# A change to a kernel

A Trainium2 kernel in raw Bass. Each change is traced through the code before it is run; then its result is given, and at the end why.

## The inputs

From the reference program:

~~~python
D_MODEL = 1024
BATCH = 1
SEQ = 256
DEPTH = 1
GRID_W = 64
CTX_LEN = 256
HEAD_DIM = 128
N_Q_HEADS = 8
N_KV_HEADS = 2
Q_PER_KV = N_Q_HEADS // N_KV_HEADS
Q_BLOCK = 128
ROPE_THETA = 10000.0
GLA_HEADS = 4
GLA_DK = D_MODEL // (2 * GLA_HEADS)
GLA_DV = D_MODEL // GLA_HEADS
GLA_GATE_RANK = 16
GLA_GATE_NORM = 16.0
GLA_CHUNK = 64
D_FF = 4 * D_MODEL
EPS = 1e-6
IN_SIZES = (
    N_KV_HEADS * HEAD_DIM,
    N_KV_HEADS * HEAD_DIM,
    GLA_HEADS * GLA_DK,
    GLA_HEADS * GLA_DV,
    GLA_GATE_RANK,
    GLA_GATE_RANK,
    N_Q_HEADS * HEAD_DIM,
    GLA_HEADS * GLA_DK,
    GLA_HEADS * GLA_DV,
    D_MODEL,
    D_MODEL,
)
N_CTX_GROUPS = 6
D_IN = int(sum(IN_SIZES))
IN_OFFSETS = tuple(int(o) for o in np.cumsum(IN_SIZES)[:-1])
CTX_COLS = int(sum(IN_SIZES[:N_CTX_GROUPS]))
N_MIXERS = 2
MLSTM_HEADS = 4
MLSTM_DK = 128
MLSTM_DV = D_MODEL // MLSTM_HEADS
MLSTM_CHUNK = 128
QK_WIDTH = MLSTM_HEADS * MLSTM_DK
V_WIDTH = MLSTM_HEADS * MLSTM_DV
PLE_DIM = 256
def setup_inputs(seed=0):
    out = dict(first_inputs(seed))
    for name, value in second_inputs(seed + 1).items():
        if name != "x":
            out[name + "_2"] = value
    return out
def setup_inputs(seed=0):
    import zlib
    import numpy as np
    out = dict(_drawn_inputs(seed))
    spreads = {}
    factors = {'norm1': 8.0,
     'q_norm': 39.29,
     'k_norm': 37.984,
     'b_gk_fwd': 8.0,
     'w_gk_bwd': 2.804,
     'b_gk_bwd': 8.0,
     'gla_norm': 22.524,
     'norm2': 17.589,
     'norm_ple_2': 200.0,
     'ple_gate_b_2': 200.0,
     'norm_mix_2': 44.96,
     'norm_mlp_2': 8.0,
     'mlstm_head_norm_2': 64.0,
     'p_2': 8.0,
     'mlstm_b_gates_2': 4.643,
     'ple_w_2': 8.0,
     'ple_gate_w_2': 8.0}
    for name, (base, spread) in spreads.items():
        noise = np.random.default_rng([zlib.crc32(name.encode()), seed]).standard_normal(out[name].shape)
        drawn = base * np.exp(spread * noise) if base else spread * noise
        out[name] = jnp.asarray(drawn.astype(out[name].dtype))
    for name, factor in factors.items():
        out[name] = (out[name] * factor).astype(out[name].dtype)
    return out
~~~

## The kernel

This version passes the check below. Parts that the changes do not touch are left out, as marked.

~~~python
from contextlib import ExitStack
import concourse.bass as bass
from concourse import mybir
import numpy as np
F32 = mybir.dt.float32
F32R = mybir.dt.float32r
U8 = mybir.dt.uint8
I32 = mybir.dt.int32
NO_SIGN = 0x7FFFFFFF
ALU = mybir.AluOpType
ACT = mybir.ActivationFunctionType
AX = mybir.AxisListType.X
P = 128
# ... lines 14 to 16 left out
TT = T // P
NC = 512
RAW = 4
EPS = 1e-6
# ... lines 21 to 25 left out
QK_SCALE = float(HD) ** -0.5
GATE_NORM = 16.0
# ... lines 28 to 33 left out
MIXER1 = ["gk", "gq", "kv", "gv0", "gv1", "aq0", "aq1", "ga0", "go0", "go1", "ga1", "wba0", "wba1", "gg0", "gg1",
          "wbg0", "wbg1", "wo0", "wo1"]
# ... lines 36 to 75 left out
class Plan:
# ... lines 77 to 84 left out
    def woven(self, n, side=(), ada=None):
        parts = [(g, q) for g in range(len(group_kinds(n))) for q in range(pieces(n, g))]
        rounds, cuts, sums = (((0, 3, 6, 9), (1, 4, 7, 10), ()) if len(parts) == 16 else
                              ((0, 2, 3, 5), (1, 3, 4, 6), ()) if ada is None else
                              ((0, 1, 2, 3), (1, 2, 3, 4), (4, 5, 6, 7)))
        after = SPLIT[SPLIT_AT[n] + 1]
        done = 0
        for i, (g, q) in enumerate(parts):
            self.steps.append(("mm", n, g, q))
            if i in rounds:
                self.steps.append(("round", after, rounds.index(i)))
            upto = (i + 1) * len(side) // len(parts)
            for s in side[done:upto]:
                self.steps += s if isinstance(s, list) else [s] if s else []
            done = upto
            if i in cuts:
                self.steps.append(("cut", after, cuts.index(i)))
            if i in sums:
                self.steps.append(("ada", ada, sums.index(i)))
            if q == pieces(n, g) - 1:
                self.steps.append(("evac", n, g))
                if g == 0:
                    for m in self.sums:
                        self.steps += [("mm", m, 0, 0), ("evac", m, 0)]
                    self.sums = []
        if ada is not None:
            self.sums = [f"ada{ada}"]
# ... lines 112 to 160 left out
def mixer1_plan():
# ... lines 162 to 168 left out
                ("turn", "n1", (2, 3)), ("mm", "gq", 0, 2), ("mm", "gq", 0, 3), ("evac", "gq", 0)])
    p.steps += p.group("gk", 2) + [("evac", "gk", 2), ("prepare",), ("mm", "gk", 3, 0), ("ada", 6, 0), ("mm", "gk", 3, 1),
                                   ("ada", 6, 1), ("mm", "gk", 3, 2), ("ada", 6, 2), ("mm", "gk", 3, 3), ("evac", "gk", 3),
                                   ("ada", 6, 3)]
    p.steps += [("mm", "lr", 0, 0), ("round", "kv", 0), ("cut", "kv", 0), ("evac", "lr", 0), ("round", "kv", 1),
                ("cut", "kv", 1), ("mm", "gq", 1, 0), ("gate", 0), ("round", "kv", 2), ("mm", "gq", 1, 1), ("log_decay", 0),
                ("cut", "kv", 2), ("round", "kv", 3), ("mm", "gq", 1, 2), ("cut", "kv", 3), ("mm", "gq", 1, 3),
                ("evac", "gq", 1)]
    p.sums = ["ada6"]
    lv, att = level_steps(), [("att", i) for i in range(N_ATT + 3)]
    parts = len(lv) / 7
    a, b, c = (round(parts * i) for i in (2, 4, 6))
    p.woven("kv", lv[:a])
    p.woven("gv0", lv[a:b])
    p.woven("gv1", lv[b:c])
    k, q = ([("rope", x, i) for i in range(5)] for x in "kq")
    p.woven("aq0", lv[c:] + [k[0], k[1]])
    gs = [("gstate", j) for j in range(6)]
    p.woven("aq1", [gs[0], k[2], gs[1], k[3], gs[2], k[4], gs[3], q[0]])
    p.woven("ga0", [gs[4], q[1], gs[5], None, q[2], ("qkturn", 0), q[3]])
    p.woven("go0", [None, att[0], ("qkturn", 1), att[1], None] + att[2:6], ada=7)
    p.woven("go1", att[6:14], ada=8)
    out = out_steps()
    p.woven("ga1", att[14:] + [("gosilu",), ("sigmoid", "ga0"), ("explog",), ("gomul",)], ada=9)
    p.woven("wba0", out[:9], ada=4)
    p.woven("wba1", [("sigmoid", "ga1"), ("explog",)] + out[9:18], ada=5)
    p.woven("gg0", out[18:] + [("merge", "gla", h, 5) for h in range(2)])
    p.woven("gg1", [("merge", "gla", h, 5) for h in range(2, 4)] + [("sigmoid", "gg0")], ada=10)
    p.sums = []
    p.steps += [("sigmoid", "gg1"), ("explog",)]
# ... lines 199 to 205 stand in the diff
def mixer2_plan():
    last = lambda j, t: ("last", "a", j, t)
    p = Plan([("round", "mq", 0), ("cut", "mq", 0), ("round", "mq", 1), ("cut", "mq", 1), ("round", "mq", 2),
              ("round", "mq", 3), last(0, 0), last(0, 1), last(1, 0), ("turn", "n3", (0, 1)), ("added", "a", 1, 0),
              last(1, 1), ("cut", "mq", 2)])
    a, b, c, d = ([("mhead", x, h) for h in range(GH)] for x in "abcd")
    sq = [("msq", h) for h in range(GH)]
    m = [{i: ("merge", "mix", h, i) for i in range(2, 6)} for h in range(GH)]
    gates = lambda i: ("mgates", i)
    p.steps += [("mm", "mq", 0, 0), ("mm", "mq", 0, 1), ("turn", "n3", (2, 3)), ("cut", "mq", 3), ("round", "mk", 0), ("mm", "mq", 1, 0),
                ("mm", "mq", 1, 1), ("norm", "n3"), ("round", "mk", 1), ("cut", "mk", 0), ("mm", "mq", 0, 2),
                ("cut", "mk", 1), ("mm", "mq", 0, 3), ("evac", "mq", 0), gates(0), ("mm", "mq", 1, 2), ("round", "mk", 2),
                ("cut", "mk", 2), ("round", "mk", 3), ("cut", "mk", 3), gates("t"), ("mm", "mq", 1, 3), ("evac", "mq", 1)]
    p.woven("mk", [None, gates(1), None, gates(2), None, None, None, gates(3)])
    p.woven("mv0", [None, a[0], None, None, b[0], a[1], None, None])
    p.woven("mo0", [c[0], [d[0], b[1]], None, sq[0], a[2], c[1], d[1], sq[1]])
    p.woven("mv1", [b[2], ("mnorm", 0), ("sigmoid", "mo0"), ("explog",), m[0][2], a[3], m[0][3], m[1][2], m[0][4],
                    m[1][3], m[1][4]])
    p.woven("mo1", [m[0][5], c[2], d[2], b[3], sq[2], c[3], d[3], m[1][5], sq[3]])
    o, e = "wmo0", "wmo1"
    half = lambda i: [("round", e, i), ("cut", e, i)]
    p.steps += [("mm", o, 0, 0), ("mnorm", 1), half(0)[0], ("mm", o, 1, 0), ("sigmoid", "mo1"), half(0)[1],
                ("explog",), m[2][2], m[3][2], half(1)[0], ("mm", o, 0, 1), ("mm", o, 1, 1), half(1)[1],
                ("mm", e, 0, 0), m[2][3], m[2][4], ("mm", e, 1, 0), m[3][3], m[3][4], m[2][5], ("mm", e, 0, 1), m[3][5],
                ("mm", e, 1, 1)]
    p.steps += half(2) + half(3)
    p.steps += [("mm", o, 0, 2), ("mm", o, 0, 3), ("evac", o, 0), ("mm", o, 1, 2), ("mm", o, 1, 3), ("evac", o, 1),
                ("round", "bu0", 0), ("cut", "bu0", 0), ("round", "bu0", 1), ("mm", e, 0, 2), ("mm", e, 0, 3),
                ("evac", e, 0), ("turn", "n4", (0, 1)), ("cut", "bu0", 1), ("mm", e, 1, 2), ("mm", e, 1, 3), ("evac", e, 1)]
    return p.steps
# ... lines 236 to 249 left out
DVE_READS = ("wba0", "wba1", "wbg0", "wbg1", "wo0", "wo1", "wmo0", "wmo1", "pg0", "pg1", "ada6", "ada7",
# ... lines 251 to 253 left out
    _e = "dve" if _k[0] in DVE_READS else "act"
    EVAC[_k] = (_e, 1 + sum(e == _e for e, _ in EVAC.values()))
ADA_ORDER = [s[1] for s in PLAN1 if s[0] == "ada" and s[2] == 0] + [11]
CUTS1 = [("pw", s[1]) if s[0] == "pcut" else (s[1] if s[0] == "cut" else f"ada{s[1]}", s[2])
         for s in PLAN1 if s[0] in ("cut", "ada", "pcut")]
CUTS = list(CUTS1)
for _n in SPLIT[SPLIT_AT["au1"]:]:
    CUTS += [("ada11", j) for j in range(4) if _n == "ad7"] + [(_n, j) for j in range(UNITS_OF[_n])]
UNIT = {u: i for i, u in enumerate(CUTS)}
UNIT_AT = {n: UNIT[n, 0] for n, j in CUTS}
N_UNITS = len(CUTS)
TURNS = ["n0", "n1", "n2", "n3", "n4", "n5"]
TURN_AT = {n: i for i, n in enumerate(TURNS)}
SHIFTED = ("n0", "n1", "n2")
BLOCKS = [(n, b) for n in ("n0", "n1") for b in range(4)]
BLOCKS += [(n, b) for n in TURNS[2:] for b in range(4)]
BLOCK_AT = {k: i for i, k in enumerate(BLOCKS)}
Y_AT, _y = {}, [0, 0]
for _n, _b in BLOCKS:
    _e = 1 if _n in SHIFTED and _b % 2 else 0
    _y[_e] += 1
    Y_AT[_n, _b] = (_e, _y[_e])
HEADS_OF = {x: [f"{x}{h}" for h in range(GH)] for x in ("gla", "mix")}
STAT_AT = {n: i for i, n in enumerate(["n0", "n1", "k", "q"] + HEADS_OF["gla"] + ["n2", "n3", "mix0", "mix1"]
                                      + ["n4", "n5"])}
MERGED = {"gla": 0, "mix": GH}
SIGMOIDS = ["ga0", "ga1", "gg0", "gg1", "mo0", "mo1"]
SQ_AT = {n: i for i, n in enumerate(["n0", "n1", "n2", "n3", "n4", "n5"])}
RES_AT = {"n2": 0, "n3": 4, "n4": 8, "n5": 12, "out": 16}
PIECES = [(t, j) for j in range(2) for t in range(TT)]
OUT_PIECES = [(t, j) for t in range(TT) for j in range(2)]
# ... lines 285 to 290 stand in the diff
N_FIRST, N_PARAMS = 3, 9
def build(nc, a, out):
    with ExitStack() as ctx:
        def sb(name, shape, dt=F32):
            return ctx.enter_context(nc.sbuf_tensor(name, shape, dt))
        def sem(name):
            return ctx.enter_context(nc.semaphore(name))
        raw = sb("raw", [P, RAW, 2, NC])
        w_hi = sb("w_hi", [P, 2, 8, NC], F32R)
        w_lo = sb("w_lo", [P, 2, 8, NC], F32R)
        act_hi = sb("act_hi", [P, KC, 2 * T], F32R)
        act_lo = sb("act_lo", [P, KC, 2 * T], F32R)
        small_hi = sb("small_hi", [P, 512], F32R)
        small_lo = sb("small_lo", [P, 768], F32R)
        pick = sb("pick", [P, 16])
        pick_r = sb("pick_r", [P, GH], F32R)
        small = sb("small", [P, 512])
        res = sb("res", [P, TT, D])
        arena = sb("arena", [P, 16, 1024])
        rows = sb("rows", [P, 2, D])
        cols = sb("cols", [P, N_COLS])
        mods = sb("mods", [P, 48, 2])
        gains = sb("gains", [P, 3, KC])
        rope = sb("rope", [P, TT, 2, HD])
        consts = sb("consts", [P, 6, P])
        lvl_mask = sb("lvl_mask", [P, N_LVL - 1, P], U8)
        stat = sb("stat", [P, 8, 16])
        mg = sb("mg", [P, 10, 16])
        gate_row = sb("gate_row", [P, 16])
        silu_c = sb("silu_c", [P, KC, 2])
# ... lines 321 to 433 left out
        group_done = sem("group_done")
        evac_act, evac_dve = sem("evac_act"), sem("evac_dve")
        dve_chain, act_chain = sem("dve_chain"), sem("act_chain")
        silu_sig, silu_ready, mods_ready = sem("silu_sig"), sem("silu_ready"), sem("mods_ready")
        row_out, row_turned = sem("row_out"), sem("row_turned")
        ada_sum_done = sem("ada_sum_done")
        gain_ready = sem("gain_ready")
        sq_act, var_ready, guess_ready = sem("sq_act"), sem("var_ready"), sem("guess_ready")
        norm_ready = sem("norm_ready")
        turned, turn_y_dve, turn_y_act, turn_hi, turn_done = (
            sem("turned"), sem("turn_y_dve"), sem("turn_y_act"), sem("turn_hi"), sem("turn_done"))
        roped, qkt_done, qkt_act, qkt_dve = (sem(n) for n in ("roped", "qkt_done", "qkt_act", "qkt_dve"))
        q_sq = sem("q_sq")
        score_done, nmax_ready, exp_done, prob_ready = (
            sem("score_done"), sem("nmax_ready"), sem("exp_done"), sem("prob_ready"))
        pt_done, pt_evac, ot_done, ot_hi, ot_lo = (
            sem("pt_done"), sem("pt_evac"), sem("ot_done"), sem("ot_hi"), sem("ot_lo"))
        go_sig, gomul_done, sig_ready = sem("go_sig"), sem("gomul_done"), sem("sig_ready")
        gs_mm, gs_ln, gs_g, gs_cum, gs_exp, gs_kd, gs_out, gs_copy = (
            sem(n) for n in ("gs_mm", "gs_ln", "gs_g", "gs_cum", "gs_exp", "gs_kd", "gs_out", "gs_copy"))
        gx_mm, gx_ln, gx_g, gx_scan, gx_eq, gx_qin = (
            sem(n) for n in ("gx_mm", "gx_ln", "gx_g", "gx_scan", "gx_eq", "gx_qin"))
        lv_arg, lv_exp, lv_z, lv_mm, lv_put = (sem(n) for n in ("lv_arg", "lv_exp", "lv_z", "lv_mm", "lv_put"))
        gout_done, gout_evac = sem("gout_done"), sem("gout_evac")
        head_sq, head_ready, head_turned, head_y, head_hi, head_lo = (
            sem(n) for n in ("head_sq", "head_ready", "head_turned", "head_y", "head_hi", "head_lo"))
        y_ready, y_turned, y_hi, y_lo = sem("y_ready"), sem("y_turned"), sem("y_hi"), sem("y_lo")
        res_ready = sem("res_ready")
        hid_done, relu_done, hsq_done, hhi_done, hlo_done = (
            sem(n) for n in ("hid_done", "relu_done", "hsq_done", "hhi_done", "hlo_done"))
# ... lines 464 to 469 stand in the diff
                             "mg_mt", "mg_md", "mg_em"))
        pick_ready, mg_hi, mg_lo, mh_bc, mh_arg, mh_exp, mh_s, mh_sd, mh_num, mh_out = (
            sem(n) for n in ("pick_ready", "mg_hi", "mg_lo", "mh_bc", "mh_arg", "mh_exp", "mh_s", "mh_sd", "mh_num", "mh_out"))
        pg_sig = sem("pg_sig")
        out_dve, out_act, stored = sem("out_dve"), sem("out_act"), sem("stored")
        sq_out, out_scale, x_gained = sem("sq_out"), sem("out_scale"), sem("x_gained")
        block = ctx.enter_context(nc.Block())
        def wait_cut(eng, u):
            eng.wait_ge(unit_cut, u + 1)
        def wait_block(eng, name, b):
            e, count = Y_AT[name, b]
            eng.wait_ge(turn_y_act if e else turn_y_dve, count)
        def gain_shift(name):
            return {"n0": (gains[:, 0], mods[:, 0:KC, 0]), "n1": (gains[:, 1], mods[:, 0:KC, 1]),
                    "n2": (gains[:, 2], mods[:, 24:32, 0])}[name]
        def wait_landed(eng, round_, slot):
            eng.wait_ge(raw_in[slot], 16 * round_ + 16)
        def wait_used(eng, n):
            if n[1] == "u":
                eng.wait_ge(hid_done, UP0[n[0]] + 2 * int(n[2:]) + 2)
            elif n[1] == "d":
                eng.wait_ge(down_done, (FF_STEPS - 1) * "ab".index(n[0]) + int(n[2:]) + 1)
            else:
                last = len(group_kinds(n)) - 1
                eng.wait_ge(group_done, GROUP_AT[n, last] + 1)
        @block.sync
        def _(sp):
            stream = a["stream"]
            for p in range(EARLY_UNITS):
                if p >= 9:
                    sp.wait_ge(strips_done, p - 8)
                sp.dma_start(early_unit(p), a["early"][p]).then_inc(ada_in[p], 16)
                if p == 7:
                    for u in (0, 1):
                        sp.dma_start(raw[:, u], stream[u]).then_inc(raw_in[u], 16)
            for u in (2, 3):
                sp.wait_ge(strips_done, u + 6)
                sp.dma_start(raw[:, u], stream[u]).then_inc(raw_in[u], 16)
            sp.dma_start(ctx_in, a["ctx"].rearrange("a (t p) n -> p (a t) n", p=P)).then_inc(ctx_loaded, 16)
            first = RAW
            rounds = (N_UNITS - first) // RAW
            with sp.Fori(0, rounds) as i:
                for s in range(RAW):
                    wait_cut(sp, RAW * i + (first - RAW + s))
                    sp.dma_start(raw[:, s], stream[RAW * i + (first + s)]).then_inc(raw_in[s], 16)
            for u in range(first + rounds * RAW, N_UNITS):
                wait_cut(sp, u - RAW)
                sp.dma_start(raw[:, u % RAW], stream[u]).then_inc(raw_in[u % RAW], 16)
            for t in range(TT):
                sp.wait_ge(out_dve, t + 1)
                sp.dma_start(out[0, t * P:(t + 1) * P, 0:NC], x_out[:, t, 0:NC]).then_inc(stored, 16)
            sp.wait_ge(stored, 32 * TT)
        @block.gpsimd
        def _(pool):
            def cuts(tiles):
                for n in tiles:
                    if CUTS[UNIT_AT[n] - 1][0] not in POOL_CUTS:
                        wait_cut(pool, UNIT_AT[n] - 1)
                    for j in range(UNITS_OF[n]):
                        u, at = UNIT_AT[n] + j, slice(2 * j, 2 * j + 2)
                        pool.wait_ge(hi_done, SUNIT_AT[n] + j + 1)
                        pool.tensor_tensor(w_lo[:, SPLIT_AT[n] % 2, at], raw[:, u % RAW],
                                           w_hi[:, SPLIT_AT[n] % 2, at].bitcast(F32), ALU.subtract).then_inc(unit_cut, 1)
            wait_cut(pool, UNIT_AT["gk"] + 3)
            pool.wait_ge(strips_done, EARLY_UNITS)
            pool.dma_start(consts[:, 1:6], a["consts"][:, 1:6]).then_inc(params_in, 16)
            for target, name in ((small[:, 0:384], "small"), (wgk, "wgk"), (rope[:, :, :, :], "rope"),
                                 (mask_in, "lvl_mask"), (lr_x[4 * RANK:4 * RANK + 1, :], "ones_row")):
                pool.dma_start(target, a[name]).then_inc(params_in, 16)
# ... lines 539 to 549 stand in the diff
            pool.dma_start(fin_row, a["norm_final"].partition_broadcast(P)).then_inc(late_in, 16)
            pool.dma_start(bias_row, a["ple_b"].partition_broadcast(P)).then_inc(late_in, 16)
            pool.wait_ge(late_in, 32)
            pool.wait_ge(res_ready, RES_AT["out"] + 2)
            pool.tensor_tensor(x_out[:, 0, NC:D], res[:, 0, NC:D], fin_row[:, NC:D], ALU.mult).then_inc(x_gained, 1)
        @block.tensor
        def _(pe):
            def product(o, w, x, x_cols, n_cols, start, stop, feature_major=False, shared=False):
                wh, wl = w[0][:, n_cols], w[1][:, n_cols]
                xh, xl = x[0][:, x_cols], x[1][:, x_cols]
                pairs = ((xl, wh), (xh, wh), (xh, wl))
                for m, (xs, ws) in enumerate(pairs):
                    left, right = (ws, xs) if feature_major else (xs, ws)
                    last = pe.matmul(o, left, right, start=start and m == 0, stop=stop and m == 2,
                                     skip_group_check=shared)
                return last
            def keep_awake(bank, n, columns=NC):
                moving = consts[:, 0:4, :].rearrange("p m n -> p (m n)")[:, 0:columns]
                for _ in range(n):
                    pe.matmul(bank[:, 0:columns], ident, moving, start=True, stop=True)
            def chunk(n, k):
                ts = SPLIT_AT[n] % 2
                return (w_hi[:, ts, k], w_lo[:, ts, k])
            def acts(k):
                return (act_hi[:, k], act_lo[:, k])
            def ada_fin(o, tile):
                pe.wait_ge(ada_sum_done, ADA_ORDER.index(tile) + 1)
                return pe.matmul(o[:, :], ones, ada_sum, start=True, stop=True)
            def mm(n, g, q):
                kind, which = group_kinds(n)[g]
# ... lines 580 to 625 left out
                elif kind == "a":
                    for k in (2 * q, 2 * q + 1):
                        if g == 0 and k % 2 == 0:
                            wait_chunks(k)
                        if n == "wo0" and k % 4 == 0:
# ... lines 631 to 655 left out
            def turn(name, quarters=range(4)):
                i = TURN_AT[name]
                source = res if name in SCALED_LATER else x_norm2 if name == "n2" else x_norm
                if name == "n3" and quarters[0] == 0:
                    pe.wait_ge(relu_done, UP0["b"])
                for b in quarters:
# ... lines 662 to 667 left out
                    elif b < TT or name == "n2":
# ... lines 669 to 944 left out
            def m_head(part, h):
                if part == "a":
# ... lines 947 to 957 left out
                    head = pick_r[0:GH, h:h + 1].broadcast_to([GH, P])
# ... lines 959 to 1020 left out
            for step in PLAN1 + [("mlp", "a")] + PLAN2 + [("mlp", "b")] + PLAN3:
# ... lines 1022 to 1048 left out
                elif kind == "mlp":
                    mlp(step[1], {"a": "n2", "b": "n4"}[step[1]])
# ... lines 1051 to 1055 left out
        def _(act):
# ... lines 1057 to 1077 left out
            def evac(n, g):
# ... lines 1079 to 1091 left out
                scale = 1.0
# ... lines 1093 to 1100 left out
                elif n in ("gk", "gq", "mq", "mk"):
                    o = {"gk": gk_x, "gq": gq_x, "mq": mq_t, "mk": mk_t}[n][:, 2 * which:2 * which + 2, :]
                    i = pair_view
                    scale = QK_SCALE if n == "gq" else 1.0
                elif n in ("gv0", "gv1"):
                    if (n, g) == ("gv0", 0):
                        act.wait_ge(masks_ready, 1)
                    o = gv[:, which, int(n[2]) * NC:(int(n[2]) + 1) * NC]
                elif n == "kv":
                    o = kv[:, which, :]
                elif n in ("ga0", "ga1", "gg0", "gg1"):
                    if n == "gg0" and which == 0:
                        act.wait_ge(gomul_done, 1)
                    if n == "ga0" and which == 0:
                        act.wait_ge(gs_kd, GH)
                    o = gate_of(n)[:, which, :]
                elif n == "pw":
                    t, j = which
                    o = pw_out[:, t, j * NC:(j + 1) * NC]
                else:
                    target = {"aq": q_in, "go": go_x, "mo": mo}.get(n[:2])
                    if n[0] == "m":
                        act.wait_ge(mr_ready, 1)
                        scale = stat[:, 2, which:which + 1]
                    if n[:2] == "mv":
                        h = 2 * int(n[2])
                        o, i = mv[:, which, h:h + 2, 0:DV], bank[:, :].rearrange("p (h e) -> p h e", h=2)
                    else:
                        o = target[:, which, int(n[2]) * NC:(int(n[2]) + 1) * NC]
                act.activation(o, i, ACT.Copy, scale=scale).then_inc(evac_act, 1)
            def square_sum(name, source):
                i = SQ_AT[name]
                if i > 0:
                    act.wait_ge(var_ready, STAT_AT[name])
                for n, (t, j) in enumerate(PIECES):
# ... lines 1136 to 1146 stand in the diff
                act.activation(stat[:, 6, s], stat[:, 3, s], ACT.Exp, scale=-0.5).then_inc(guess_ready, 1)
            def square_out(i):
                t, j = OUT_PIECES[i]
                if i == 0:
                    act.wait_ge(var_ready, STAT_AT["n5"] + 1)
                for p, (lo, hi) in enumerate(OUT_HALVES[i]):
                    act.wait_ge(res_ready, RES_AT["out"] + i + p + 1)
                    c = 2 * t + j + p
                    act.activation(junk[:, i % 2 * NC + lo:i % 2 * NC + hi], res[:, t, j * NC + lo:j * NC + hi],
                                   ACT.Square, accum_out=stat[:, 4, c:c + 1]).then_inc(sq_out, 1)
            def rows_out(t):
                act.wait_ge(out_scale, t + 1)
                if t == 0:
                    act.wait_ge(x_gained, 1)
                act.activation(x_out[:, t, NC:D], x_out[:, t, NC:D], ACT.Copy,
                               scale=stat[:, 6, t:t + 1]).then_inc(out_act, 1)
                act.wait_ge(out_act, t + 1)
                act.dma_start(out[0, t * P:(t + 1) * P, NC:D], x_out[:, t, NC:D]).then_inc(stored, 16)
            def turn(name, quarters=range(4)):
                i, y = TURN_AT[name], turn_y
                half = T if name == "n1" else 0
                for b in quarters:
                    if name in SHIFTED and b % 2 == 0:
                        gain, shift = gain_shift(name)
                        act.wait_ge(turned, 4 * i + b + 2)
                        if name == "n1":
                            act.wait_ge(turn_done, BLOCK_AT["n0", b + 1] + 1)
                        act.wait_ge(gain_ready, {"n0": 1, "n1": 2, "n2": 5}[name] + (b if name != "n2" else 0))
                        for k in range(4):
                            at = 4 * (b // TT) + k
                            ins = act.activation(y[:, b + 1, k], psum[5 + b][:, k * P:(k + 1) * P], ACT.Identity,
                                                 scale=gain[:, at:at + 1], bias=shift[:, at:at + 1])
# ... lines 1179 to 1182 left out
            def attention(i):
# ... lines 1184 to 1194 left out
                if i < N_ATT:
# ... lines 1196 to 1199 left out
                    act.activation(prob[:, i % 3, :], psum[4 + i % 2][:, :], ACT.Exp, bias=stat[:, 0, i:i + 1],
                                   scale=q_scale[:, 0, at:at + 1], accum_out=stat[:, 1, i:i + 1]).then_inc(exp_done, 1)
            def log1p_exp(o, i, done, n):
                chain(act.activation(o, i, ACT.Abs))
                chain(act.activation(o, o, ACT.Exp, scale=-1.0))
                act.activation(o, o, ACT.Ln, bias=1.0).then_inc(done, 1)
            def gla_state(j):
# ... lines 1207 to 1212 left out
                if 0 <= h < GH:
# ... lines 1214 to 1216 left out
                    act.activation(gs_b.rearrange("p t d n -> p (t d n)"), psum[5][:, :], ACT.Exp,
                                   scale=1.0 / GATE_NORM).then_inc(gs_exp, 1)
# ... lines 1219 to 1227 left out
            def gla_keep(h):
                act.wait_ge(lv_arg, (h + 1) * N_LVL)
                act.activation(gx_b[h % 2], gx_b[h % 2], ACT.Exp, scale=1.0 / GATE_NORM).then_inc(gx_eq, 1)
            def gla_level(s):
                n = s + 1
                if n < N_ITEMS and n % PER_HEAD > 0:
# ... lines 1234 to 1237 left out
                    for m in range(2):
                        ins = act.activation(gx_z[k % 3][:, m].rearrange("p (n h t) -> p n h t", h=2, t=LEVELS[k % N_LVL]),
                                             crossed(gx_d[k % 2], m, LEVELS[k % N_LVL]), ACT.Exp,
                                             scale=(2 * m - 1) / GATE_NORM)
                    ins.then_inc(lv_exp, 1)
            def gla_out(h):
# ... lines 1244 to 1248 left out
                if h >= 1:
                    act.wait_ge(var_ready, STAT_AT[f"gla{h}"])
                for t in range(TT):
                    b = psum[7][:, t * DV:(t + 1) * DV]
                    ins = act.activation(b, b, ACT.Square, accum_out=stat[:, 4, t:t + 1])
# ... lines 1254 to 1266 left out
            def head_squares(h):
                act.wait_ge(mh_out, h + 1)
                if h == 0:
                    act.wait_ge(var_ready, STAT_AT["mix0"])
                for t in range(TT):
                    ins = act.activation(slots(10)[:, t * DV:(t + 1) * DV], head_of("mix", h)[:, t, :], ACT.Square,
                                         accum_out=stat[:, 4, 2 * h + t:2 * h + t + 1])
# ... lines 1274 to 1287 left out
            def hidden(tag, i, c):
# ... lines 1289 to 1294 left out
                for g in range(2):
# ... lines 1296 to 1298 left out
                    act.activation(act_hi[:, 4 * c + 2 * g:4 * c + 2 * g + 2, T:2 * T],
                                   hid_r[:, g].rearrange("p (b t) -> p b t", b=2), ACT.Square).then_inc(hhi_done, 1)
# ... lines 1301 to 1332 left out
            def m_gates(part):
# ... lines 1334 to 1339 left out
                elif part == 3:
# ... lines 1341 to 1343 left out
                    act.activation(mg[:, 9, :], mg[:, 8, :], ACT.Exp, scale=-1.0).then_inc(mg_em, 1)
            def m_head(part, h):
                if part == "a":
                    act.wait_ge(mh_arg, h + 1)
                    act.activation(m_d, m_d, ACT.Exp, scale=-1.0).then_inc(mh_exp, 1)
# ... lines 1349 to 1353 left out
            for step in PLAN1 + [("mlp", "a")] + PLAN2 + [("mlp", "b")] + PLAN3:
# ... lines 1355 to 1383 left out
                elif kind == "pcut":
# ... lines 1385 to 1394 left out
                elif kind == "rope":
                    if step[1] == "q" and step[2] % 2 == 0:
# ... lines 1397 to 1400 left out
                        for t in range(TT):
                            half = slice(j * NC, (j + 1) * NC)
                            act.activation(slots(14 + t)[:, half], q_in[:, t, half], ACT.Square).then_inc(q_sq, 1)
# ... lines 1404 to 1441 left out
                elif kind == "mlp":
                    mlp(step[1], {"a": "n2", "b": "n4"}[step[1]])
# ... lines 1444 to 1452 left out
        def _(dve):
# ... lines 1454 to 1472 left out
            def ada(tile, j):
# ... lines 1474 to 1478 left out
                for k in range(2):
# ... lines 1480 to 1483 left out
                    if j > 0 and k == 0:
                        wait_cut(dve, UNIT[n, j - 1])
                    ins = dve.scalar_tensor_tensor(out=ada_sum, in0=w, scalar=c, in1=ada_sum, op0=ALU.mult,
                                                   op1=ALU.add)
                    if k == 0:
                        chain(ins)
                    else:
                        ins.then_inc(unit_cut, 1)
                if j == 3:
                    wait_cut(dve, u)
                    if tile in GT_TILES:
                        r = 32 * GT_TILES.index(tile)
                        dve.wait_ge(b_rows_in, 64)
                        dve.tensor_tensor(ada_sum[r:r + 1, :], ada_sum[r:r + 1, :], b_rows[r:r + 1, :],
                                          ALU.add).then_inc(ada_sum_done, 1)
                    else:
                        dve.tensor_copy(stat[:, 7, 15:16], ada_sum[:, 0:1]).then_inc(ada_sum_done, 1)
            def rstd_start(n, width, at=0):
                dve.tensor_scalar(stat[:, 5, at:at + n], stat[:, 4, at:at + n], 1.0 / width, EPS, ALU.mult,
                                  ALU.add).then_inc(var_ready, 1)
            def rstd_finish(name, n, at=0):
                v, y, w = (stat[:, r, at:at + n] for r in (5, 6, 7))
                dve.wait_ge(guess_ready, STAT_AT[name] + 1)
                chain(dve.tensor_tensor(w, y, y, ALU.mult))
                chain(dve.tensor_tensor(w, w, v, ALU.mult))
                chain(dve.tensor_scalar(w, w, -0.5, 1.5, ALU.mult, ALU.add))
                chain(dve.tensor_tensor(y, y, w, ALU.mult))
            def rstd(name, n, width, at=0):
                rstd_start(n, width, at)
                rstd_finish(name, n, at)
# ... lines 1514 to 1519 stand in the diff
                if name == "n1":
                    dve.wait_ge(turned, 4)
                    dve.wait_ge(ctx_loaded, 16)
                norm_sums(name, source)
                if name in SCALED_LATER:
                    return
                if name == "n2":
                    for b in range(TT):
                        norm_quarter(b)
                    return
                for t in range(TT):
                    dve.tensor_scalar(x_norm[:, t, :], source[:, t, :], stat[:, 6, t:t + 1], None,
                                      ALU.mult).then_inc(norm_ready, 1)
            def norm_quarter(b):
                t, half = b % TT, slice(b // TT * NC, (b // TT + 1) * NC)
                dve.tensor_scalar(x_norm2[:, t, half], res[:, t, half], stat[:, 6, t:t + 1], None,
                                  ALU.mult).then_inc(norm_ready, 1)
            def turn(name, quarters=range(4)):
                i, y = TURN_AT[name], turn_y
                half = T if name == "n1" else 0
                if name in SHIFTED:
                    gain, shift = gain_shift(name)
                else:
                    at = {"n3": C_MIX, "n4": C_MLP, "n5": C_PLE}[name]
                    gain = cols[:, at:at + KC]
                def lo(b):
                    dve.wait_ge(turn_hi, BLOCK_AT[name, b] + 1)
                    c = half + (b % TT) * P
                    s = slice(4 * (b // TT), 4 * (b // TT) + 4)
                    lo_part(act_lo[:, s, c:c + P], y[:, b], act_hi[:, s, c:c + P]).then_inc(turn_done, 1)
                for b in quarters:
# ... lines 1551 to 1555 left out
                    if name in SHIFTED:
                        for k in range(4):
                            at = 4 * (b // TT) + k
                            ins = dve.tensor_scalar(y[:, b, k], psum[4 + b][:, k * P:(k + 1) * P], gain[:, at:at + 1],
                                                    shift[:, at:at + 1], ALU.mult, ALU.add)
                    else:
                        s = slice(4 * (b // TT), 4 * (b // TT) + 4)
                        src = psum[4 + b][:, :].rearrange("p (k t) -> p k t", k=4)
                        ins = dve.tensor_tensor(y[:, b], src, gain[:, s].unsqueeze(2).broadcast_to([P, 4, P]), ALU.mult)
# ... lines 1565 to 1567 left out
                    if name == "n2" and b == 0:
# ... lines 1569 to 1579 left out
            def evac(n, g):
# ... lines 1581 to 1587 left out
                if kind == "fin":
                    c, s = 4 * int(n[3:]), stat[:, 7, 0:4]
                    chain(dve.tensor_reduce(s, bank[:, :].rearrange("p (b k) -> p b k", b=4), AX, ALU.add))
                    dve.tensor_tensor(mods[:, c:c + 4, 0], s, cols[:, C_ADA + c:C_ADA + c + 4],
                                      ALU.add).then_inc(evac_dve, 1)
# ... lines 1593 to 1596 left out
                elif n[:3] == "wbg":
# ... lines 1598 to 1604 left out
                    dve.tensor_tensor(y, y, ga_half[j][:, which, :], ALU.add).then_inc(y_ready, 1)
# ... lines 1606 to 1611 left out
                elif n[:3] == "wmo":
                    half = slice(int(n[3]) * NC, (int(n[3]) + 1) * NC)
                    dve.tensor_tensor(res[:, which, half], res[:, which, half], bank[:, :],
                                      ALU.add).then_inc(evac_dve, 1)
                    dve.wait_ge(evac_dve, count)
                    dve.tensor_copy(stat[:, 7, 14:15], res[:, which, half][:, 0:1]).then_inc(res_ready, 1)
                else:
# ... lines 1619 to 1623 left out
                    for lo, hi in OUT_HALVES[i]:
                        dve.scalar_tensor_tensor(out=e_[:, lo:hi], in0=bank[:, lo:hi], scalar=stat[:, 6, which:which + 1],
                                                 in1=bias_row[:, j * NC + lo:j * NC + hi], op0=ALU.mult,
                                                 op1=ALU.add).then_inc(evac_dve, 1)
# ... lines 1628 to 1636 left out
            def add_res(t, half, x):
                dve.tensor_tensor(res[:, t, half], res[:, t, half], x, ALU.add).then_inc(res_ready, 1)
            def rope_keys(part):
# ... lines 1640 to 1643 left out
                g = qk_row[:, 1, :].unsqueeze(1).broadcast_to([P, KVH, HD])
                if part < 2:
                    for t in (2 * part, 2 * part + 1):
                        chain(dve.tensor_tensor(a_, heads[t], heads[t], ALU.mult))
                        chain(dve.tensor_reduce(stat[:, 4, t * KVH:(t + 1) * KVH], a_, AX, ALU.add))
# ... lines 1649 to 1653 left out
                for t in ((0,), (1,), (2, 3))[part - 2]:
                    x = heads[t]
                    r = stat[:, 6, t * KVH:(t + 1) * KVH].unsqueeze(2).broadcast_to([P, KVH, HD])
# ... lines 1657 to 1661 left out
                    cos = rope[:, t, 0, :].unsqueeze(1).broadcast_to([P, KVH, HD])
# ... lines 1663 to 1665 left out
                    for s in range(2):
                        w = sin[:, :, s, :].unsqueeze(1).broadcast_to([P, KVH, 2, HD // 4])
                        ins = dve.tensor_tensor(swap(b_)[:, :, :, s, :], swap(x)[:, :, :, 1 - s, :], w, ALU.mult)
                    chain(ins)
                    ins = dve.tensor_tensor(x, a_, b_, ALU.add)
# ... lines 1671 to 1674 left out
            def rope_queries(part):
# ... lines 1676 to 1679 left out
                if part % 2 == 0:
                    if j == 0:
                        gain = qk_row[:, 0, :].rearrange("p (x s f) -> p x s f", x=2, s=2)
                        ins = dve.tensor_tensor(rope[:, :, 0, :], rope[:, :, 0, :],
                                                qk_row[:, 0, :].unsqueeze(1).broadcast_to([P, TT, HD]), ALU.mult)
# ... lines 1685 to 1688 left out
                    for t in range(TT):
                        dve.wait_ge(q_sq, 2 * j + t + 1)
                        c = t * QH + j * (QH // 2)
                        ins = dve.tensor_reduce(stat[:, 4, c:c + QH // 2], split(slots(14 + t)[:, half]), AX, ALU.add)
# ... lines 1693 to 1697 left out
                for t in range(TT):
                    x = split(q_in[:, t, half])
                    a_, b_ = (split(slots(i)[:, half]) for i in (14, 15))
                    cos = rope[:, t, 0, :].unsqueeze(1).broadcast_to([P, QH // 2, HD])
                    sin = rope[:, t, 1, :].rearrange("p (x s f) -> p x s f", x=2, s=2)
                    dve.tensor_tensor(a_, x, cos, ALU.mult)
                    for s in range(2):
                        w = sin[:, :, s, :].unsqueeze(1).broadcast_to([P, QH // 2, 2, HD // 4])
                        ins = dve.tensor_tensor(halves(b_)[:, :, :, s, :], halves(x)[:, :, :, 1 - s, :], w, ALU.mult)
                    chain(ins)
                    ins = dve.tensor_tensor(x, a_, b_, ALU.add)
# ... lines 1709 to 1733 left out
            def gla_state(j):
                h = j - 1
                if 0 <= h < GH:
                    dve.wait_ge(gs_exp, h + 1)
                    keys = gk_ctx[:, :, h * HD:(h + 1) * HD].unsqueeze(2).broadcast_to([P, 2, 2, HD])
# ... lines 1739 to 1750 left out
            def gla_decay(h):
                dve.wait_ge(gx_g, h + 1)
                b = gx_b[h % 2]
                dve.tensor_tensor_scan(b[:, 0, :], gx_l[:, 0, :], gx_l[:, 0, :], 0.0, ALU.add, ALU.bypass)
                dve.tensor_tensor_scan(b[:, 1, ::-1], gx_l[:, 1, ::-1], gx_l[:, 1, ::-1], 0.0, ALU.add,
# ... lines 1756 to 1763 left out
            def gla_level(s):
                n = s - 3
                if 0 <= n < N_ITEMS:
# ... lines 1767 to 1772 left out
                    if e == 0:
                        dve.scalar_tensor_tensor(out=to[:, 0:2, :], in0=blocks, scalar=2.0,
                                                 in1=ident.unsqueeze(1).broadcast_to([P, 2, P]), op0=ALU.mult,
# ... lines 1776 to 1778 left out
                    else:
                        dve.wait_ge(lv_put, n)
                        mask = lvl_mask[:, e - 2, :].unsqueeze(1).broadcast_to([P, 2, P])
# ... lines 1782 to 1801 left out
            def merge(name, h, part):
# ... lines 1803 to 1821 left out
                elif part == 4:
                    dve.wait_ge(head_turned, n + 1)
                    first = {"gla": C_GLA, "mix": C_HEAD}[name] + 2 * h
                    gain = cols[:, first:first + 2].unsqueeze(1).unsqueeze(3).broadcast_to([P, TT, 2, P])
# ... lines 1826 to 1851 left out
            def mlp(tag, name):
                if tag == "a":
                    dve.scalar_tensor_tensor(out=gains[:, 2], in0=mods[:, 32:40, 0], scalar=1.0,
                                             in1=cols[:, C_N2:C_N2 + KC], op0=ALU.add, op1=ALU.mult).then_inc(gain_ready, 1)
# ... lines 1856 to 1882 left out
            def last_down(tag, j, t):
# ... lines 1884 to 1889 left out
                else:
                    dve.scalar_tensor_tensor(out=res[:, t, half], in0=psum[2 * t + j][:, :],
                                             scalar=stat[:, 2, t:t + 1], in1=res[:, t, half], op0=ALU.mult,
                                             op1=ALU.add).then_inc(res_ready, 1)
            def final_scale(t):
# ... lines 1895 to 1901 left out
                if len(OUT_HALVES[i]) > 1:
                    chain(dve.tensor_scalar(v, a_, b_, c_, ALU.add, ALU.add))
                else:
                    chain(dve.tensor_tensor(v, a_, b_, ALU.add))
                chain(dve.tensor_scalar(v, v, -0.5 / D, -0.5 * EPS, ALU.mult, ALU.add))
                chain(dve.tensor_scalar(y.bitcast(I32), v.bitcast(I32), -0.5, float(ROOT_BITS), ALU.mult, ALU.add))
                for n in range(3):
                    chain(dve.tensor_scalar(w, y, y, v, ALU.mult, ALU.mult))
                    ins = dve.scalar_tensor_tensor(out=y, in0=w, scalar=1.5, in1=y, op0=ALU.add, op1=ALU.mult)
# ... lines 1911 to 1922 left out
            def m_gates(part):
                if part == "t":
                    dve.wait_ge(mg_mm, 2)
                    dve.wait_ge(mr_ready, 1)
                    for t in range(TT):
                        ins = dve.scalar_tensor_tensor(out=mg_g[:, t], in0=psum[5][:, 16 * t:16 * t + 16],
                                                       scalar=stat[:, 2, t:t + 1], in1=gate_row[:, :], op0=ALU.mult,
                                                       op1=ALU.add)
# ... lines 1931 to 1947 left out
                elif part == 3:
# ... lines 1949 to 1951 left out
                    chain(dve.tensor_tensor(mg[:, 8, :], psum[7][:, 0:16], mg[:, 6, :], ALU.add))
                    dve.tensor_scalar(mg[:, 8, :], mg[:, 8, :], LOWEST, None, ALU.max).then_inc(mg_md, 1)
            def m_head(part, h):
# ... lines 1955 to 1967 left out
                elif part == "b":
                    dve.wait_ge(mh_exp, h + 1)
                    diag = m_d.rearrange("p j (b c) -> p j b c", c=P)[:, :, 0:3:2, :]
                    chain(dve.tensor_tensor(diag, diag, tri_pair.unsqueeze(1).broadcast_to([P, 2, 2, P]), ALU.mult))
# ... lines 1972 to 1978 left out
                elif part == "d":
# ... lines 1980 to 1996 left out
                    for t, lo, hi, bank, c in spans(1):
                        o = m_h[:, t, h * DV + lo:h * DV + hi]
                        ins = dve.scalar_tensor_tensor(out=o, in0=bank[:, c:c + hi - lo],
                                                       scalar=stat[:, 0, 2 * t + 1:2 * t + 2], in1=o, op0=ALU.mult,
                                                       op1=ALU.add)
                    ins.then_inc(mh_out, 1)
            for step in PLAN1 + [("mlp", "a")] + PLAN2 + [("mlp", "b")] + PLAN3:
# ... lines 2004 to 2022 left out
                elif kind == "prepare":
# ... lines 2024 to 2028 left out
                    dve.tensor_tensor(pick[0:32, :], ident[0:32, 0:16], ident[0:32, 16:32], ALU.add).then_inc(pick_ready, 1)
# ... lines 2030 to 2032 left out
                elif kind == "mods":
# ... lines 2034 to 2040 left out
                    dve.tensor_tensor(mods[:, 0:16, :].rearrange("p (a c) v -> p a c v", a=2)[:, :, at, :], sums,
                                      bias.unsqueeze(3).broadcast_to([P, 2, 4, 2]), ALU.add).then_inc(mods_ready, 1)
                    dve.wait_ge(mods_ready, half + 1)
                    for v in range(2):
                        dve.scalar_tensor_tensor(out=gains[:, v, at], in0=mods[:, KC + 4 * half:KC + 4 * half + 4, v],
                                                 scalar=1.0, in1=cols[:, C_N1 + 4 * half:C_N1 + 4 * half + 4],
                                                 op0=ALU.add, op1=ALU.mult).then_inc(gain_ready, 1)
# ... lines 2048 to 2051 left out
                elif kind == "pcut":
# ... lines 2053 to 2094 left out
                elif kind == "mlp":
                    mlp(step[1], {"a": "n2", "b": "n4"}[step[1]])
# ... lines 2097 to 2179 left out
~~~

## The check

Each version is built for the chip and then run in the instruction-level simulator with its race detector on. The run must end, and the outputs must be finite and agree with the reference within bounds. A version can fail by a data race, a semaphore race, a deadlock, NaN or inf, wrong values, a read of memory that it has not written, or a refusal by the build. The simulator fills memory that was never written with NaN and refuses most reads of bytes that still belong to an earlier tile.

## Change 1, to the kernel above

~~~diff
--- before.py
+++ after.py
@@ -199,7 +199,7 @@
     y = [("yturn", i) for i in range(4)]
     p.woven("wbg0", [None] * 6 + [y[0]] + [None])
     p.woven("wbg1", [("pload",), y[1]] + [None] * 3 + [y[2]] + [None] * 2)
-    p.woven("wo0", [None, y[3], ("pcut", 0)] + [None] * 5)
+    p.woven("wo0", [None, None, [("pcut", 0), y[3]]] + [None] * 5)
     p.woven("wo1", [None, ("pcut", 1)] + [None] * 6)
     p.steps += [("mm", "pw", g, 0) for g in range(3)]
     return p.steps
@@ -285,6 +285,7 @@
 OUT_HALVES = [(0, NC)], [(0, NC)], [(0, NC)], [(0, NC // 2), (NC // 2, NC)]
 ROOT_BITS = 0x1EF759DF
 QK_BLOCKS = (tuple(zip(range(4), (7, 6, 4, 5))), ((4, 7), (5, 6)))
+ROOT_ON_POOL = ("n2",)
 SCALED_LATER = ("n3", "n4", "n5")
 AWAKE = {}
 UP0 = {"a": 0, "b": 2 * FF_STEPS}
@@ -464,6 +465,7 @@
         down_done, acc_done = sem("down_done"), sem("acc_done")
         gt_done, gt_ready = sem("gt_done"), sem("gt_ready")
         mr_ready, me_ready = sem("mr_ready"), sem("me_ready")
+        root_set = sem("root_set")
         ones_set = sem("ones_set")
         mg_mm, mg_rows, mg_raw, mg_ln, mg_ls, mg_cum, mg_ud, mg_ut, mg_max, mg_mt, mg_md, mg_em = (
             sem(n) for n in ("mg_mm", "mg_rows", "mg_raw", "mg_ln", "mg_ls", "mg_cum", "mg_ud", "mg_ut", "mg_max",
@@ -539,11 +541,18 @@
             for target, name in ((qk_row[:, 0, :], "q_norm"), (qk_row[:, 1, :], "k_norm"), (gate_row[:, :], "b_gates")):
                 pool.dma_start(target, a[name].partition_broadcast(P)).then_inc(params_in, 16)
             pool.wait_ge(ot_done, N_ATT)
+            root = stat[:, 2, 15:16]
+            pool.memset(root, -0.5).then_inc(root_set, 1)
             for r in range(4):
                 pool.dma_start(b_rows[32 * r:32 * r + 1, :], a["b_rows"][r:r + 1, :]).then_inc(b_rows_in, 16)
             pool.wait_ge(gout_done, GH)
             pool.dma_start(res[:, :, :], a["x"].rearrange("a (t p) n -> p (a t) n", p=P)).then_inc(x_again, 16)
             pool.dma_start(p_in, a["p_t"]).then_inc(p_loaded, 16)
+            pool.wait_ge(root_set, 1)
+            for name in ROOT_ON_POOL:
+                pool.wait_ge(var_ready, STAT_AT[name] + 1)
+                pool.tensor_tensor(stat[:, 6, 0:TT], stat[:, 5, 0:TT], root.broadcast_to([P, TT]),
+                                   ALU.pow).then_inc(guess_ready, 1)
             cuts(POOL_CUTS)
             pool.wait_ge(res_ready, RES_AT["n4"] + 4)
             pool.wait_ge(hid_done, UP0["b"] + 6)
@@ -1136,11 +1145,14 @@
                     if name in RES_AT:
                         act.wait_ge(res_ready, RES_AT[name] + n + 1)
                     ins = act.activation(junk[:, n % 2 * NC:(n % 2 + 1) * NC], source[:, t, j * NC:(j + 1) * NC],
-                                         ACT.Square, accum_out=stat[:, 4, 2 * t + j:2 * t + j + 1])
+                                         ACT.Square, scale=1.0 / 32.0 if name in ROOT_ON_POOL else 1.0,
+                                         accum_out=stat[:, 4, 2 * t + j:2 * t + j + 1])
                     if n == 1:
                         chain(ins)
                 ins.then_inc(sq_act, 1)
             def guess(name, n, at=0):
+                if name in ROOT_ON_POOL:
+                    return
                 s = slice(at, at + n)
                 act.wait_ge(var_ready, STAT_AT[name] + 1)
                 chain(act.activation(stat[:, 3, s], stat[:, 5, s], ACT.Ln))
@@ -1514,6 +1526,11 @@
             def norm_sums(name, source):
                 dve.wait_ge(sq_act, SQ_AT[name] + 1)
                 pairs = stat[:, 4, 0:4].rearrange("p (t j) -> p t j", t=TT)
+                if name in ROOT_ON_POOL:
+                    dve.scalar_tensor_tensor(out=stat[:, 5, 0:TT], in0=pairs[:, :, 0], scalar=EPS, in1=pairs[:, :, 1],
+                                             op0=ALU.add, op1=ALU.add).then_inc(var_ready, 1)
+                    dve.wait_ge(guess_ready, STAT_AT[name] + 1)
+                    return
                 chain(dve.tensor_tensor(stat[:, 4, 0:TT], pairs[:, :, 0], pairs[:, :, 1], ALU.add))
                 rstd(name, TT, D)
             def norm(name, source):
~~~

### Trace

1. The hunks, in order.
 - `mixer1_plan`: in `wo0`, `y[3]` moves from side slot 1 to slot 2, behind `("pcut", 0)`. This touches step order on PE, ACT and DVE.
 - Constants: `ROOT_ON_POOL = ("n2",)`.
 - New semaphore `root_set`.
 - Pool: a memset of `stat[:, 2, 15:16]` to -0.5, then for n2 a wait on `var_ready` and a `pow` from `stat[:, 5, 0:2]` to `stat[:, 6, 0:2]` that increments `guess_ready`.
 - ACT `square_sum`: scale 1/32 for n2. ACT `guess`: returns at once for n2.
 - DVE `norm_sums`: for n2, one fused add into `stat[:, 5, 0:2]`, then a wait on `guess_ready`, in place of sum, variance and Newton step.

2. The weaving of `wo0`. The new side list is None, None, a list of two, and five None, so its length is 8. The table with `ada is None` and other than 16 parts gives rounds (0,2,3,5) and cuts (1,3,4,6). With 8 parts, `upto = i + 1`, so one slot goes out per part. Before: i=1 gives mm(0,1), y3, cut 0; i=2 gives mm(0,2), round 1, pcut 0. After: i=1 gives mm(0,1), cut 0; i=2 gives mm(0,2), round 1, pcut 0, y3. `self.steps += s if isinstance(s, list)` unpacks the inner list correctly. `CUTS1` picks only cut, ada and pcut steps, and their order is still cut 0, pcut 0, cut 1, so unit numbers and the stream order do not move.

3. Does mm(`wo0`, 0, 2) now wait on a transpose that PE issues only afterwards? That piece covers k = 4 and 5, and the code has `if n == "wo0" and k % 4 == 0:` with its body left out. The slots of the four turns suggest which block each one is. y0 is in slot 6 of `wbg0`, after group 0 was evacuated at part 3. y1 is in slot 1 of `wbg1`. y2 is in slot 5 of `wbg1`, again after that tile's group 0. y3 comes after the whole of `wbg1`. That is the order (t0, half 0), (t1, half 0), (t0, half 1), (t1, half 1).

4. Under that order, group 0 of `wo0` (token tile 0) needs y0 at k=0 and y2 at k=4. Group 1 (tile 1) needs y1 and y3, with y3 first needed at part i=6. y3 now goes out at i=2, four parts ahead. The neighbouring wait `if g == 0 and k % 2 == 0: wait_chunks(k)` is limited to g == 0, while the `wo0` wait is not, which fits a wait per token tile. If the unseen body asked for both tiles at k=4, PE would block on itself; the printed lines lean the other way. This remains the weak point of the hunk.

5. Could pcut 0 ahead of y3 block ACT or DVE? The stream refill of a unit waits for the cut four units earlier, and those cuts lie earlier in the plan. The source for `pload` comes from `p_in`, whose DMA the pool issues before the new waits. pcut needs nothing that y3 makes. y3 needs `y_ready` from `wbg1`, which is earlier still. The PSUM bank that y3 uses is not shown; the move stays inside group 0, before `("evac", "wo0", 0)` at i=3.

6. Memset of `stat[:, 2, 15:16]`. Attention indexes `stat[:, 0, i]` and `stat[:, 1, i]` by item, so if row 2 holds a per-item value, column 15 may be used there. The memset follows `pool.wait_ge(ot_done, N_ATT)`, so every attention output product has finished, with the probabilities it read. Later printed uses of row 2 are `stat[:, 2, t:t + 1]` and `which`, columns 0 and 1. `ada` uses row 7, column 15. No printed line overwrites the constant before its read. Write and read are both on the pool, and the Trainium skill's GPSIMD page warns that consecutive Pool instructions do not order the cores. `pool.wait_ge(root_set, 1)` supplies the wait.

7. Semaphore counts. `STAT_AT` is n0 0, n1 1, k 2, q 3, gla0 to gla3 4 to 7, n2 8, n3 9. The pool waits for `var_ready` >= 9. DVE's fused add makes that ninth increment, as `rstd_start` did. The pool then lifts `guess_ready` from 8 to 9, and DVE waits for 9. Can ACT's tenth come before the pool's ninth? ACT's n3 guess waits for `var_ready` 10, which DVE issues only after seeing `guess_ready` 9. Can the pool's ninth overtake ACT's eighth? DVE waited for 8 in gla3's `rstd_finish` before n2. The two incrementing engines are strictly ordered. ACT's `guess` return removes n2's increment there, so nothing counts twice.

8. Data order around n2. ACT's accumulations into `stat[:, 4, 0:4]` finish before `sq_act`, and DVE waits for `SQ_AT[name] + 1`. The fused add reads row 4 and writes row 5, and its completion raises `var_ready`. ACT's next overwrite of row 4, for n3, waits for `STAT_AT["n3"]` = 9, the same event. The old in-place sum in row 4 and its chain are gone, and no n2 reader of that sum remains. Row 5's former reader, ACT's Ln for gla3, had finished by `guess_ready` 8.

9. For n2, row 6 changes writer from ACT and DVE to pool. Earlier DVE readers (the gla merges) precede the fused add in DVE's strict FIFO, whose completion the pool waits for. An ACT reader would precede `sq_act`, on which the fused add waited. `norm_quarter` reads row 6 on DVE after `dve.wait_ge(guess_ready, STAT_AT[name] + 1)`, and a Pool instruction's semaphore fires when its data is in SBUF.

10. Values. Square with scale 1/32 gives x²/1024, so the two accumulators sum to the mean for D = 1024. `(p0 + EPS) + p1` adds EPS once. Power -0.5 gives 1/sqrt(mean + EPS), so no Newton step is needed. `rstd_finish` is skipped by the return, and `norm` goes on to `norm_quarter` for both tiles.

11. Operand legality. The inputs and output are SBUF float32, [128, 2], with root broadcast by a zero step along the free dimension. GPSIMD has no PSUM access, and none is asked of it. The Trainium skill does not say whether `pow` is among its tensor_tensor operations; no shown rule excludes it.

12. Does the pool's new wait hold up something that n2 itself needs? `cuts(POOL_CUTS)` now starts after `var_ready` 9, and the contents of `POOL_CUTS` are left out. The x reload and `p_in` DMA come before the wait, so `res` and `pload` are served. If the first pool tile belonged to the first MLP, its cuts would be needed only after n2. If it were au0, ACT's rounds of au0 wait only for PE to finish `wo0` and on landings freed by cuts four units back (wo1 and pw), so n2 could still be reached. A pool tile consumed before `wo1` ends would deadlock. The next pool waits, `RES_AT["n4"] + 4` and `UP0["b"] + 6`, place this block late, between n2 and the second MLP.

13. Weighing. Counts, values and orderings close on printed lines. The residual risks are the unseen `wo0` wait at k=4 and the contents of `POOL_CUTS`, both of which would show as a deadlock, and then build acceptance of `pow`. The riskiest new access is the pool's write to `stat[:, 6, 0:TT]`, closed by its wait on `var_ready` and DVE's wait on `guess_ready`. The forecast is a pass, with deadlock as the likeliest alternative.

Verdict before the run: it passes the check (chance of passing: 73 in 100).

### Result

The version passed the check. It also gave the right result on a Trainium2 chip.

## Why change 1 passed

A near version failed with a data race:

~~~text
RaceCondition: Single-core race (core 0)
WRITE(stat) without proper synchronization with prior op WRITE(stat) which is Pool instruction #5, but this WRITE is only synchronized with Pool instructions through #4.
Prior Instruction I-140 :  PL Memset out=[dt.float32@stat_set+47:[[128, 128], [1, 1]]] mode=Const constant=3204448256  update:S[root_set]++1
Current Instruction I-6758 : DVE TensorReduce wait:S[score_done]>=16 out=[dt.float32@stat_set+47:[[128, 128], [1, 1]]] in=[dt.float32@bank5_set:[[512, 128], [1, 512]]] op=AluOpType.max axis=AxisListType.X  update:S[dve_chain]++1
~~~

From that version to this one:

~~~diff
--- before.py
+++ after.py
@@ -533,6 +533,4 @@
                         pool.tensor_tensor(w_lo[:, SPLIT_AT[n] % 2, at], raw[:, u % RAW],
                                            w_hi[:, SPLIT_AT[n] % 2, at].bitcast(F32), ALU.subtract).then_inc(unit_cut, 1)
-            root = stat[:, 2, 15:16]
-            pool.memset(root, -0.5).then_inc(root_set, 1)
             wait_cut(pool, UNIT_AT["gk"] + 3)
             pool.wait_ge(strips_done, EARLY_UNITS)
@@ -544,4 +542,6 @@
                 pool.dma_start(target, a[name].partition_broadcast(P)).then_inc(params_in, 16)
             pool.wait_ge(ot_done, N_ATT)
+            root = stat[:, 2, 15:16]
+            pool.memset(root, -0.5).then_inc(root_set, 1)
             for r in range(4):
                 pool.dma_start(b_rows[32 * r:32 * r + 1, :], a["b_rows"][r:r + 1, :]).then_inc(b_rows_in, 16)
~~~

The easiest place to break was the scratch column that holds the exponent, `stat[:, 2, 15:16]`. Attention on DVE also writes it. In the near version the memset stood before `wait_cut(pool, UNIT_AT["gk"] + 3)`, so nothing ordered it against DVE. The message pairs Pool memset I-140 at `stat_set+47` with DVE `TensorReduce` I-6758 (max over a PSUM bank, waiting `S[score_done]>=16`), which writes the same offset. With rows of 16, +47 is row 2, column 15. The race detector found no wait tying that write to the memset. Had the memset landed first, the maximum would also have replaced -0.5 before `ALU.pow` read it; that consequence was not run.

In this version the memset follows `pool.wait_ge(ot_done, N_ATT)`. The attention outputs are then complete, so the row maxima they depend on have been written and used. `pool.wait_ge(root_set, 1)` orders the memset before the `pow`. The `pow` itself is fenced by `pool.wait_ge(var_ready, STAT_AT[name] + 1)` before it and DVE's `dve.wait_ge(guess_ready, STAT_AT[name] + 1)` after it. The rule, from the message, is that two writes of the same bytes by different engines need proper synchronization between them, here a semaphore wait.

The trace in hindsight. The forecast was right. Step 6 decided it: it suspected attention's use of row 2, column 15, and closed it with the `ot_done` wait; the message confirms that collision. Step 3 inferred the turn order from slots while the `wo0` wait body is left out, and step 12 rested on the left-out contents of `POOL_CUTS`; the pass settles both deadlock doubts. Step 11 left open whether `pow` is accepted on Pool; the pass and the chip run settle that for these operands. Steps 7 to 10 recount correctly: n2 is at 8, so both waits ask for 9, and 1/32 squared is 1/1024 for D = 1024.

To carry over. When a change puts a constant into a spare column of a shared statistics buffer, find every engine that writes or reads that column, and check that the constant's write waits for their last use of it before the constant, that its read waits for the write, and that nothing overwrites the constant before that read.
